# A change to a kernel

A Trainium2 kernel in raw Bass. Each change is traced through the code before it is run; then its result is given, and at the end why.

## The inputs

From the reference program:

~~~python
D_MODEL = 1024
BATCH = 1
SEQ = 512
DEPTH = 1
DEC_BATCH = 8
DEC_SEQ = 4
PAST_LEN = 1024
PAGE_SIZE = 128
HEAD_DIM = 64
N_Q_HEADS = 8
N_KV_HEADS = 2
Q_PER_KV = N_Q_HEADS // N_KV_HEADS
WINDOW = 128
ATTN_BLOCK = 128
ATTN_WIDTH = N_Q_HEADS * HEAD_DIM
KV_WIDTH = N_KV_HEADS * HEAD_DIM
CONV_WIDTH = D_MODEL // 4
CONV_K = 3
N_MEM = 256
N_MEM_HEADS = 4
MEM_WIDTH = N_MEM_HEADS * HEAD_DIM
MIX_WIDTH = ATTN_WIDTH + CONV_WIDTH + MEM_WIDTH
IN_WIDTH = ATTN_WIDTH + 2 * KV_WIDTH + 3 * CONV_WIDTH + MEM_WIDTH
N_EXPERTS = 32
TOP_K = 4
D_FF = D_MODEL
SWIGLU_LIMIT = 7.0
SWIGLU_ALPHA = 1.702
MOE_BLOCK = 128
EPS = 1e-5
ATTN_SCALE = HEAD_DIM ** -0.5
kernel_name = "hybrid_swa_shortconv_memxattn_moe_step"
_drawn_inputs = setup_inputs
def setup_inputs(seed: int = 0) -> dict:
    key = jax.random.key(seed)
    ks = jax.random.split(key, 24)
    f32 = jnp.float32
    win_len = min(WINDOW, PAST_LEN)
    def nrm(k, shape, scale):
        return jax.random.normal(k, shape, f32) * scale
    return {
        'x_prompt': nrm(ks[0], (BATCH, SEQ, D_MODEL), 1.0),
        'x_sample': nrm(ks[1], (DEC_BATCH, DEC_SEQ, D_MODEL), 1.0),
        'mem_prompt': nrm(ks[2], (BATCH, N_MEM, D_MODEL), 1.0),
        'cache_win_k': nrm(ks[3], (DEPTH, DEC_BATCH, win_len, N_KV_HEADS, HEAD_DIM), 1.0),
        'cache_win_v': nrm(ks[4], (DEPTH, DEC_BATCH, win_len, N_KV_HEADS, HEAD_DIM), 1.0),
        'state_conv': nrm(ks[5], (DEPTH, DEC_BATCH, CONV_K - 1, CONV_WIDTH), 1.0),
        'cache_mem_k': nrm(ks[6], (DEPTH, DEC_BATCH, N_MEM, N_MEM_HEADS, HEAD_DIM), 1.0),
        'cache_mem_v': nrm(ks[7], (DEPTH, DEC_BATCH, N_MEM, N_MEM_HEADS, HEAD_DIM), 1.0),
        'g_attn_norm': 1.0 + nrm(ks[8], (DEPTH, D_MODEL), 0.01),
        'w_in': nrm(ks[9], (DEPTH, D_MODEL, IN_WIDTH), D_MODEL ** -0.5),
        'conv_w': nrm(ks[10], (DEPTH, CONV_K, CONV_WIDTH), CONV_K ** -0.5),
        'attn_sinks': nrm(ks[11], (DEPTH, N_Q_HEADS), 0.5),
        'g_mem_norm': 1.0 + nrm(ks[12], (DEPTH, D_MODEL), 0.01),
        'w_mem_kv': nrm(ks[13], (DEPTH, D_MODEL, 2 * MEM_WIDTH), D_MODEL ** -0.5),
        'g_mix_out': 1.0 + nrm(ks[14], (DEPTH, MIX_WIDTH), 0.01),
        'w_out': nrm(ks[15], (DEPTH, MIX_WIDTH, D_MODEL), MIX_WIDTH ** -0.5),
        'g_ffn_norm': 1.0 + nrm(ks[16], (DEPTH, D_MODEL), 0.01),
        'w_router': nrm(ks[17], (DEPTH, D_MODEL, N_EXPERTS), D_MODEL ** -0.5),
        'b_router': nrm(ks[18], (DEPTH, N_EXPERTS), 0.01),
        'w_gate_up': nrm(ks[19], (DEPTH, N_EXPERTS, D_MODEL, 2 * D_FF), D_MODEL ** -0.5),
        'b_gate_up': nrm(ks[20], (DEPTH, N_EXPERTS, 2 * D_FF), 0.01),
        'w_down': nrm(ks[21], (DEPTH, N_EXPERTS, D_FF, D_MODEL), D_FF ** -0.5),
        'b_down': nrm(ks[22], (DEPTH, N_EXPERTS, D_MODEL), 0.01),
        'g_final': 1.0 + nrm(ks[23], (D_MODEL,), 0.01),
    }
def setup_inputs(seed=0):
    import zlib
    import numpy as np
    out = dict(_drawn_inputs(seed))
    spreads = {}
    factors = {'g_mem_norm': 2.885, 'b_gate_up': 8.0, 'b_down': 8.0, 'g_final': 5.795}
    for name, (base, spread) in spreads.items():
        noise = np.random.default_rng([zlib.crc32(name.encode()), seed]).standard_normal(out[name].shape)
        drawn = base * np.exp(spread * noise) if base else spread * noise
        out[name] = __import__('jax').numpy.asarray(drawn.astype(out[name].dtype))
    for name, factor in factors.items():
        out[name] = (out[name] * factor).astype(out[name].dtype)
    return out
~~~

## The kernel

This version passes the check below. Parts that the changes do not touch are left out, as marked.

~~~python
from contextlib import ExitStack
import numpy as np
import concourse.bass as bass
from concourse import mybir
F32 = mybir.dt.float32
F32R = mybir.dt.float32r
I32 = mybir.dt.int32
U32 = mybir.dt.uint32
ALU = mybir.AluOpType
ACT = mybir.ActivationFunctionType
AX = mybir.AxisListType
P = 128
# ... lines 13 to 17 left out
NTT = 5
# ... lines 19 to 21 left out
NE, TOPK = 32, 4
# ... lines 23 to 25 left out
ROWS = [P, P, P, P, NSM]
HALF = NT // 2
BIG = -1e30
CAP = 104
EXTRA = 20
FROM_TABLE = 10
# ... lines 32 to 82 left out
def build(nc, x_prompt, x_sample, mem_prompt, cache_win_k, cache_win_v, win_kT, mem_kT, cache_mem_v,
# ... lines 84 to 87 left out
    with ctx:
# ... lines 89 to 98 left out
        def sem(name):
            if name not in sems:
                sems[name] = ctx.enter_context(nc.semaphore(name))
            return sems[name]
# ... lines 103 to 127 left out
        flag_i = sb("flag_i", 1, I32)
        eid_i = sb("eid_i", EXTRA + 1, I32)
# ... lines 130 to 133 left out
        ident = c_("ident")
# ... lines 135 to 194 left out
        hot = view(area_r, a[0], [2, NTT, CAP])
        a[0] += 2 * NTT * CAP
        NVC = NE + EXTRA + 2
# ... lines 198 to 206 left out
        cnt = moe_buf([NE])
        nbig = max(NTT * TOPK, EXTRA) * NE
# ... lines 209 to 250 left out
        banks = [psum[:, i * 512:(i + 1) * 512] for i in range(8)]
# ... lines 252 to 256 left out
            return "ld_wo7" if t == 7 else ld_x(3 if t == 0 else 4)
        def x_bank(half):
# ... lines 259 to 264 stand in the diff
        def split(ap, n):
            return ap.rearrange("p (a b) -> p a b", a=n)
# ... lines 267 to 279 left out
        HALF_UNITS = [1 if kind in ("sswa", "smem") else 2 for kind, n, nh, w in UNITS]
# ... lines 281 to 333 left out
        def _(sp):
# ... lines 335 to 404 left out
            for j in range(NTT):
# ... lines 406 to 415 left out
                sp.dma_start(hn_tbl[j * P:j * P + ROWS[j], :], hnr[0:ROWS[j], j % 2, :]).then_inc(sem(f"st_hn{j % 2}"), 16)
            sp.wait_ge(sem("lg_pe"), NTT)
            sp.wait_ge(sem("sq_pe"), NTT)
            for par, n in ((0, 3), (1, 2)):
                sp.wait_ge(sem(f"st_h{par}"), 16 * n)
                sp.wait_ge(sem(f"st_hn{par}"), 16 * n)
            sp.wait_ge(sem("gathered"), 16)
            sp.wait_ge(sem("group_pe"), 2)
            for q in range(3, 6):
                load_chunk(0, q)
            sp.wait_ge(sem("route_ready"), 1)
            flag = sp.value_load(flag_i[0:1, 0:1], min_val=0, max_val=1)
# ... lines 428 to 446 left out
            for n in range(2 * UB):
                refills(n)
                if n == 2 * UB - 1:
                    sp.wait_ge(sem("table"), 16 * NTT * TOPK)
# ... lines 451 to 478 left out
            with sp.If(flag > 0):
                sp.wait_ge(sem("st_y"), 16 * NTT)
                sp.wait_ge(sem("ld_yl"), 16)
                e = sp.value_load(eid_i[0:1, 0:1], min_val=0, max_val=NE - 1)
# ... lines 483 to 487 left out
                with sp.Fori(0, EXTRA // UB) as it:
                    for u in range(UB):
                        n = it * UB + (NE + u)
                        e = sp.value_load(eid_i[0:1, bass.ds(it * UB + u, 1)], min_val=0, max_val=NE - 1)
                        refill(3, e, n * HALVES - 4)
                        refill(4, e, n * HALVES - 2)
                        f = sp.value_load(eid_i[0:1, bass.ds(it * UB + (u + 1), 1)], min_val=0, max_val=NE - 1)
# ... lines 495 to 501 left out
                sp.wait_ge(sem("w_used"), (NE + EXTRA) * HALVES + 2)
                sp.wait_ge(sem("w_low"), (NE + EXTRA) * HALVES + 4)
                for q in range(2):
                    sp.wait_ge(sem(f"chunk{q}"), 16 * (NE + EXTRA + 1))
                sp.dma_start(gfin, g_final.rearrange("(a n) -> a n", a=1).broadcast_to([P, D])).then_inc(sem("ld_gf"), 16)
                sp.wait_ge(sem("scattered"), (NE + EXTRA - 1) * 16)
# ... lines 508 to 511 left out
        def _(pool):
# ... lines 513 to 537 left out
            def bias_rows(n, part):
                pool.wait_ge(sem(("ld_vec_bias0", "ld_mem0_bias1", "ld_mem1_bias2")[part]), n * 16 + 32)
                if not isinstance(n, int):
# ... lines 541 to 552 left out
            for j in range(1, NTT):
# ... lines 554 to 558 left out
                if j == 1:
# ... lines 560 to 562 left out
                    nc.gpsimd.memset(posm, -1.0).then_inc(sem("rv_ready"), FROM_TABLE - 1)
# ... lines 564 to 571 left out
            def slots(n, k):
                if isinstance(n, int) and n < FROM_TABLE:
                    return
# ... lines 575 to 585 stand in the diff
                pool.reg_add(bound, none, CAP * NE - 1)
                for i in range(first, last):
                    n = ROWS[i // TOPK]
                    nc.gpsimd.indirect_dma_start(
                        slot_tbl[:, :], bass.IndirectOffsetOnAxis(ap=slot_i[0:n, i:i + 1].bitcast(U32), axis=0),
                        slot_row[0:n, i, :], None, bounds_check=bound, oob_is_err=False).then_inc(sem("table"), 16)
# ... lines 592 to 596 left out
            def gather(n, k, table=False):
                if not table:
                    pool.wait_ge(sem("idx_ready"), counted(n) + 1)
                pool.reg_add(bound, none, NT - 1)
                nc.gpsimd.indirect_dma_start(
                    xg[0:CAP, k % 2, :], None, hn_tbl[:, :],
                    bass.IndirectOffsetOnAxis(ap=idx_i[0:CAP, k % UB:k % UB + 1].bitcast(U32), axis=0),
                    bounds_check=bound, oob_is_err=False).then_inc(sem("gathered"), 16)
            def scatter(n, k):
                pool.wait_ge(sem("yrow_ready"), n * 2)
                wait(pool, "scattered", n * 16 - 16)
                pool.reg_add(bound, none, NT - 1)
                nc.gpsimd.indirect_dma_start(
                    y_tbl[:, :], bass.IndirectOffsetOnAxis(ap=idx_i[0:CAP, (k - 1) % UB:(k - 1) % UB + 1].bitcast(U32), axis=0),
                    yrow[0:CAP, (k - 1) % 2, :], None,
                    bounds_check=bound, oob_is_err=False, compute_op=ALU.add).then_inc(sem("scattered"), 16)
            def head(m):
                if m:
                    slots(m, 0)
                    gather(m, 0)
                    for part in range(3):
                        bias_rows(m, part)
                slots(m + 1, 1)
# ... lines 620 to 628 stand in the diff
                    scatter(n, k)
                if not last:
                    if overflow:
# ... lines 632 to 634 left out
                if table:
                    table_slots(n + 2, k + 2)
                if old or table:
# ... lines 638 to 644 stand in the diff
            gather(0, 0)
            pool.wait_ge(sem("gates_ready"), 3)
            head(0)
            pool.wait_ge(sem("route_ready"), 1)
            flag = pool.value_load(flag_i[0:1, 0:1], min_val=0, max_val=1)
            for par, n in ((0, 3), (1, 2)):
                pool.wait_ge(sem(f"st_h{par}"), 16 * n)
            for u in range(2 * UB):
                period(u, u)
            with pool.Fori(2, NE // UB - 1) as it:
                for u in range(UB):
                    period(it * UB + u, u, table=True)
            last_slots = bass.IndirectOffsetOnAxis(ap=idx_i[0:CAP, UB - 1:UB].bitcast(U32), axis=0)
            def rows_last(blocks, times):
                pool.wait_ge(sem("ld_gf"), 16 * times)
                pool.wait_ge(sem("scattered"), (blocks - 1) * 16)
                pool.reg_add(bound, none, NT - 1)
                nc.gpsimd.indirect_dma_start(yl[0:CAP, :], None, y_tbl[:, :], last_slots,
                                             bounds_check=bound, oob_is_err=False).then_inc(sem("ld_yl"), 16)
# ... lines 664 to 667 left out
            def last_store(times):
                pool.reg_add(bound, none, NT - 1)
# ... lines 670 to 673 left out
                nc.gpsimd.indirect_dma_start(y_out[:, :], last_slots, yl[0:CAP, :], None,
                                             bounds_check=bound, oob_is_err=False).then_inc(sem("st_last"), 16)
# ... lines 676 to 678 left out
            with pool.If(flag == 0):
                last_store(1)
            with pool.Else():
                head(NE)
                with pool.Fori(0, EXTRA // UB) as it:
                    for u in range(UB):
                        period(it * UB + (NE + u), u, overflow=True)
                rows_last(NE + EXTRA, 2)
                last_store(2)
        @block.scalar
        def _(ac):
# ... lines 690 to 738 left out
            def softmax_exp(i, part=0):
                kind, n, nh, w = UNITS[i]
                s, par, m = s_view(i), 8 * (i % 2), nh // HALF_UNITS[i]
                if part == 0:
# ... lines 743 to 745 left out
                    if kind in ("swa", "sswa"):
                        nc.scalar.activation(esum[:, par:par + nh], sarg[:, par:par + nh], ACT.Exp)
                for h in range(part * m, part * m + m):
                    src = s_psum(i)[:, h, :] if kind in ("mem", "smem") else s[:, h, :]
                    last = nc.scalar.activation(s[:, h, :], src, ACT.Exp, bias=negm[:, par + h:par + h + 1], scale=SCALE,
                                                accum_out=rsum[:, par + h:par + h + 1])
# ... lines 752 to 812 left out
            def h_square(j):
                n = ROWS[j]
                ac.wait_ge(sem("h_part"), 6 * (j + 1) if j < 4 else 26)
                wait(ac, f"st_hn{j % 2}", 16 * (j // 2))
# ... lines 817 to 928 left out
            def x_high(n):
                for half in range(2):
                    ac.wait_ge(sem("xg_pe"), n * 2 + (half + 1))
# ... lines 932 to 1004 left out
            for par, n in ((0, 3), (1, 2)):
                ac.wait_ge(sem(f"st_h{par}"), 16 * n)
                ac.wait_ge(sem(f"st_hn{par}"), 16 * n)
            for i in (10, 11, 12):
                high_part(-1, i, True)
            ac.wait_ge(sem("route_ready"), 1)
            flag = ac.value_load(flag_i[0:1, 0:1], min_val=0, max_val=1)
# ... lines 1012 to 1039 left out
        def _(dv):
            chain = [0]
            def link(ins):
                chain[0] += 1
                ins.then_inc(sem("dve_chain"), 1)
                dv.wait_ge(sem("dve_chain"), chain[0])
# ... lines 1046 to 1068 left out
            def x_low(r):
                cols = slice((r - 2) * P, (r - 2) * P + row_tile(r)[1])
                dv.wait_ge(sem("xh_ready"), r - 1)
                v.tensor_tensor(xl[:, :, cols], xT0[:, :, cols], xh[:, :, cols], ALU.subtract).then_inc(sem("xl_ready"), 1)
# ... lines 1073 to 1106 left out
            def scores(i):
                kind, n, nh, w = UNITS[i]
                s, par = s_view(i), 8 * (i % 2)
# ... lines 1110 to 1122 left out
                if kind in ("swa", "sswa"):
# ... lines 1124 to 1126 left out
                    v.tensor_tensor(sarg[:, par:par + nh], negm[:, par:par + nh], sink[:, sk], ALU.add).then_inc(sem("negm_ready"), 1)
                else:
                    v.tensor_scalar(negm[:, par:par + nh], mx[:, 0:nh], -SCALE, None, ALU.mult).then_inc(sem("negm_ready"), 1)
# ... lines 1130 to 1179 left out
            def square_sums(j):
                n, par = ROWS[j], j % 2
# ... lines 1182 to 1184 left out
                v.tensor_reduce(sqs[:, par, 1:3, 0:n], sq[:, 4:8, 0:n].rearrange("p (c t) n -> p c n t", c=2), AX.X, ALU.add).then_inc(sem("sq_sums"), 1)
# ... lines 1186 to 1196 left out
            def h_parts(j, xs):
                n, par = ROWS[j], j % 2
                if xs[0] == 0:
                    dv.wait_ge(sem("rs3_ready"), j + 1)
                    dv.wait_ge(sem(f"ld_xr{par}"), 16 * (j // 2 + 1))
                    wait(dv, f"st_h{par}", 16 * (j // 2))
                for x in xs:
# ... lines 1204 to 1207 left out
                    v.scalar_tensor_tensor(
                        out=hrow[0:n, par, cols], in0=ring_bank("part", j, x)[0:n, :], scalar=rs3[0:n, j * 3 + part:j * 3 + part + 1],
                        in1=xr[0:n, par, cols] if x % 3 == 0 else hrow[0:n, par, cols], op0=ALU.mult, op1=ALU.add).then_inc(sem("h_part"), 1)
# ... lines 1211 to 1220 left out
            def h_norm(j):
                n, par = ROWS[j], j % 2
# ... lines 1223 to 1225 left out
                v.scalar_tensor_tensor(out=hnr[0:n, par, :], in0=hrow[0:n, par, :], scalar=rsh[0:n, j:j + 1], in1=gffn[0:n],
                                       op0=ALU.mult, op1=ALU.mult).then_inc(sem("hn_ready"), 1)
            def h_norm_half(j, half):
                n, par, cols = ROWS[j], j % 2, slice(half * 512, (half + 1) * 512)
                dv.wait_ge(sem("rsh_ready"), j + 1)
                v.scalar_tensor_tensor(out=hnr[0:n, par, cols], in0=hrow[0:n, par, cols], scalar=rsh[0:n, j:j + 1], in1=gffn[0:n, cols],
# ... lines 1232 to 1267 left out
            def first_slots(j0, j1):
                return v.tensor_tensor(hot[:, 0, j0:j1, :], c_("slot").rearrange("p (o s) -> p o s", o=1).broadcast_to([P, j1 - j0, CAP]),
# ... lines 1270 to 1281 left out
            v.memset(eid_i[:, EXTRA:EXTRA + 1], 0).then_inc(sem("eid_zero"), 1)
# ... lines 1283 to 1368 left out
            places(NTT - 2, NTT, P)
            first_slots(NTT - 2, NTT).then_inc(sem("hot_ready"), 1)
# ... lines 1371 to 1376 stand in the diff
                v.tensor_tensor(hot[:, k % 2], c_("slot").rearrange("p (o s) -> p o s", o=1).broadcast_to([P, NTT, CAP]),
                                posm[:, :, bass.ds(n, 1)].broadcast_to([P, NTT, CAP]), ALU.is_equal).then_inc(sem("hot_ready"), 1)
# ... lines 1379 to 1385 stand in the diff
            def table_keys():
                link(v.tensor_scalar(key_base[:, :], c_("iota"), -1.0, float(TOP_KEY), ALU.mult, ALU.add))
# ... lines 1388 to 1404 left out
                    link(last)
            def low_part(n, i, last=False):
# ... lines 1407 to 1413 stand in the diff
            flag = dv.value_load(flag_i[0:1, 0:1], min_val=0, max_val=1)
            with dv.If(flag > 0):
                for par, n in ((0, 3), (1, 2)):
                    dv.wait_ge(sem(f"st_hn{par}"), 16 * n)
                c0 = chain[0]
                nb, ci, cx, t0 = (wk[:, r, 0:NE] for r in (9, 10, 11, 6))
                link(v.tensor_scalar(nb, cnt, CAP + 0.5, None, ALU.is_gt))
                for b in range(2, BLOCKS):
                    link(v.scalar_tensor_tensor(out=nb, in0=cnt, scalar=b * CAP + 0.5, in1=nb, op0=ALU.is_gt, op1=ALU.add))
# ... lines 1423 to 1430 left out
                sel, tmp, shf = (b[:, 0:EXTRA * NE].rearrange("p (i e) -> p i e", e=NE) for b in (big1, big2, big3))
                for i in range(EXTRA):
# ... lines 1433 to 1438 left out
                one = wk[:, 7, 0:EXTRA]
                link(v.tensor_reduce(one, sel, AX.X, ALU.add))
                link(v.tensor_scalar(one, one, -1.0, None, ALU.add))
                for j in range(NTT):
                    pj, gj = posm[:, j, NE:NE + EXTRA], gate[:, j, NE:NE + EXTRA]
                    pe_ = posm[:, j:j + 1, 0:NE].broadcast_to([P, EXTRA, NE])
# ... lines 1445 to 1448 left out
                    link(v.tensor_tensor(tmp, gate[:, j:j + 1, 0:NE].broadcast_to([P, EXTRA, NE]), sel, ALU.mult))
                    link(v.tensor_reduce(gj, tmp, AX.X, ALU.add))
                for i in range(EXTRA):
                    link(v.tensor_tensor(tmp[:, i, :], sel[:, i, :], c_("iota"), ALU.mult))
                link(v.tensor_reduce(one, tmp, AX.X, ALU.add))
                link(v.tensor_copy(eid_i[:, 0:EXTRA], one))
                link(gate_parts(P, 0, NTT, NE, NE + EXTRA))
                skipped = chain[0] - c0
            with dv.Else():
                v.memset(eid_i[:, 0:EXTRA], 0).then_inc(sem("dve_chain"), skipped)
            dv.wait_ge(sem("dve_chain"), chain[0])
            v.memset(mx, 0.0).then_inc(sem("route_ready"), 1)
            def x_low(n):
                for half in range(2):
                    hs = slice(half * 4, half * 4 + 4)
                    dv.wait_ge(sem("x_high"), n * 2 + (half + 1))
                    v.tensor_tensor(xL[:, hs, :], split(x_bank(half)[:, 0:4 * CAP], 4), xH[:, hs, :], ALU.subtract).then_inc(sem("x_low"), 1)
            def act_low(n, fh):
                hs = slice(fh * 4, fh * 4 + 4)
                dv.wait_ge(sem("act_high"), n * 2 + (fh + 1))
                v.tensor_tensor(aL[:, hs, :], split(banks[6 + fh][:, 0:4 * CAP], 4), aH[:, hs, :], ALU.subtract).then_inc(sem("act_low"), 1)
# ... lines 1470 to 1473 left out
            def swiglu(n, fh):
                m = n * 2 + fh
                u, g = up[0:CAP, fh, :], sg[0:CAP, fh, :]
                dv.wait_ge(sem("sig_ready"), m + 1)
                v.scalar_tensor_tensor(out=g, in0=banks[2 * fh][0:CAP, :], scalar=LIMIT, in1=g, op0=ALU.min, op1=ALU.mult).then_inc(sem("glu_made"), 1)
                dv.wait_ge(sem("glu_made"), m + 1)
                dv.wait_ge(sem("up_ready"), m + 1)
                v.scalar_tensor_tensor(out=u, in0=u, scalar=1.0, in1=g, op0=ALU.add, op1=ALU.mult).then_inc(sem("glu_ready"), 1)
            def head(m):
                if m:
                    for i in (10, 11):
# ... lines 1485 to 1498 stand in the diff
            def row_means(j, times):
                n = ROWS[j]
# ... lines 1501 to 1517 left out
            def last_rows(times):
                dv.wait_ge(sem("ld_yl"), 16 * times)
                dv.wait_ge(sem("w_used"), NE * HALVES + (times - 1) * (EXTRA * HALVES + 2))
# ... lines 1521 to 1527 left out
                v.scalar_tensor_tensor(out=ssl[0:CAP, 0:1], in0=ssl[0:CAP, 0:1], scalar=EPS, in1=ssl[0:CAP, 1:2],
                                       op0=ALU.add, op1=ALU.add).then_inc(sem("ssl_ready"), 1)
                dv.wait_ge(sem("rsl_ready"), 1)
# ... lines 1531 to 1537 stand in the diff
                    if i == 6:
                        clip_up(n, 1)
                        if not last:
                            x_low(n + 1)
                    if i == (7 if last else 9):
                        act_low(n, 1)
# ... lines 1544 to 1546 left out
                    if i == 10 and old:
                        slot_info(n + 2, k + 2)
                    if not last or i + 2 < 10:
# ... lines 1550 to 1567 stand in the diff
                        row_weights(1, 1)
            head(0)
            for u in range(2 * UB):
                period(u, u)
            with dv.Fori(2, NE // UB - 1) as it:
                for u in range(UB):
                    period(it * UB + u, u, table=True)
# ... lines 1575 to 1577 left out
            with dv.If(flag == 0):
                last_rows(1)
            with dv.Else():
                dv.wait_ge(sem("w_used"), NE * HALVES)
                head(NE)
                with dv.Fori(0, EXTRA // UB) as it:
                    for u in range(UB):
                        period(it * UB + (NE + u), u)
                dv.wait_ge(sem("gathered"), (NE + EXTRA + 2) * 16)
                row_means(2, 2)
                row_weights(0, 2)
                row_weights(1, 2)
                row_means(3, 2)
                row_means(4, 2)
                rows_final(2)
                last_rows(2)
        @block.tensor
        def _(pe):
            mm, tr = nc.tensor.matmul, nc.tensor.transpose
            def spare(count, bank, tile):
                for _ in range(count):
                    mm(bank[:, 0:P], tile, tile, start=True, stop=True)
            pe.wait_ge(sem("spare_bias_in"), 1)
            spare(8, banks[7], kvr[:, 0, 0:P])
            pe.wait_ge(sem("ld_cst"), 16)
            def rows_T(r):
# ... lines 1604 to 1609 left out
                for half in range(2):
                    for k in range(4):
                        kk = half * 4 + k
                        last = tr(banks[2 * (r % 2) + half][:, k * P:k * P + n], ap[:, kk * P:(kk + 1) * P], ident[0:n, 0:n])
                    last.then_inc(sem("xT_pe"), 1)
            def mem_kv(m, half):
                pe.wait_ge(sem(f"ld_wm{half}"), 16)
                for k in range(half * 4, half * 4 + 4):
                    last = mm(banks[4 + m][:, :], memT[:, k, m * P:(m + 1) * P], wm[:, k, :], start=(k == 0), stop=(k == KD - 1))
# ... lines 1619 to 1633 left out
            def mem_keys():
                pe.wait_ge(sem("mkv_ready"), 2)
                for m in range(2):
                    for c in range(2):
                        last = tr(banks[4][:, c * 256 + m * P:c * 256 + (m + 1) * P], mkv[:, m, c * P:(c + 1) * P], ident)
                last.then_inc(sem("mkv_pe"), 1)
            def z_half(t, half, ks=range(KD)):
# ... lines 1641 to 1647 left out
                for k in ks:
                    mm(bank, wh[:, k, :], xh[:, k, cols], start=(k == 0), stop=False)
                    mm(bank, wh[:, k, :], xl[:, k, cols], start=False, stop=False)
                    last = mm(bank, wl[:, k, :], xh[:, k, cols], start=False, stop=(k == KD - 1))
                if ks[-1] == KD - 1:
                    last.then_inc(sem("z_pe"), 1)
            def scores(i):
# ... lines 1655 to 1657 left out
                if kind == "swa":
# ... lines 1659 to 1661 left out
                    for t in range(4):
                        for g in range(2):
                            rows = slice(g * HD, (g + 1) * HD)
                            last = mm(swa_psum(n, g * 4 + t), zT[rows, t, n * P:(n + 1) * P],
                                      zT[rows, 8, (n + 1) * P - w:(n + 1) * P], start=True, stop=True)
                elif kind == "mem":
# ... lines 1668 to 1674 left out
                    for h in range(4):
                        rows = slice((h % 2) * HD, (h % 2 + 1) * HD)
                        last = mm(banks[S_BANK[i] + h % 2][:, (h // 2) * 256:(h // 2 + 1) * 256],
                                  zT[rows, 6 + h // 2, n * P:(n + 1) * P], mkT[rows, h // 2, :], start=True, stop=True)
                elif kind == "sswa":
                    pe.wait_ge(sem("ld_kc"), 32)
                    pe.wait_ge(sem("qbd_ready"), 1)
                    for r in range(2):
                        for b4 in range(4):
                            mm(banks[0][b4 * 32:(b4 + 1) * 32, r * 160:r * 160 + P], qbd[:, 4 * r + b4].rearrange("p v n -> p (v n)"),
                               kcT[:, 4 * r + b4, :], start=True, stop=True)
                    for r in range(2):
                        last = mm(banks[0][:, r * 160 + P:(r + 1) * 160], qbd[:, 4 * r:4 * r + 4].rearrange("p b v n -> p (b v n)"),
                                  zT[:, 8, NPR:NT], start=True, stop=True)
                else:
                    pe.wait_ge(sem("ld_mck"), 16)
                    pe.wait_ge(sem("qbd_ready"), 2)
                    for r in range(2):
                        for c in range(2):
                            for b4 in range(4):
                                last = mm(banks[2][b4 * 32:(b4 + 1) * 32, r * 256:(r + 1) * 256], mqbd[:, c, 4 * r + b4, :],
# ... lines 1696 to 1701 left out
            def probs_T(i, ks):
# ... lines 1703 to 1708 left out
                for k in ks:
# ... lines 1710 to 1712 left out
                    if kind == "swa":
                        g, half = (k, 1) if n == 0 else (k // 2, k % 2)
                        off = half * P if w == 256 else 0
                        for t in range(4):
                            last = tr(bank[:, t * P:(t + 1) * P], s[:, g * 4 + t, off:off + P], ident)
                    elif kind == "mem":
                        for x in range(4):
                            last = tr(bank[:, x * P:(x + 1) * P], s[:, k * 2 + x // 2, (x % 2) * P:(x % 2 + 1) * P], ident)
                    elif kind == "sswa":
                        for r in range(2):
                            tr(bank[:, r * P:(r + 1) * P], s[:, r, 0:P], ident)
                            last = tr(bank[0:32, 256 + r * P:256 + (r + 1) * P], s[:, r, P:160], ident)
                    else:
                        for r in range(2):
                            for half in range(2):
                                last = tr(bank[:, (2 * r + half) * P:(2 * r + half + 1) * P], s[:, r, half * P:(half + 1) * P], ident)
                    last.then_inc(sem("job_pe"), 1)
            def values(i):
# ... lines 1731 to 1734 left out
                if kind == "swa":
                    halves = [1] if n == 0 else [0, 1]
                    for g in range(2):
                        for half in halves:
                            last = mm(bank[g * HD:(g + 1) * HD, :], kvr[:, n - 1 + half, P + g * HD:P + (g + 1) * HD],
                                      pT[:, g * 2 + half, :], start=(half == halves[0]), stop=(half == 1))
                elif kind == "mem":
                    for h in range(4):
                        for half in range(2):
                            last = mm(bank[(h % 2) * HD:(h % 2 + 1) * HD, (h // 2) * P:(h // 2 + 1) * P],
                                      mkv[:, half, 256 + h * HD:256 + (h + 1) * HD], pT[:, h % 2, ((h // 2) * 2 + half) * P:((h // 2) * 2 + half + 1) * P],
                                      start=(half == 0), stop=(half == 1))
                elif kind == "sswa":
                    pe.wait_ge(sem("ld_kc"), 32)
                    for r in range(2):
                        for b4 in range(4):
                            col = (4 * r + b4) * 32
                            mm(bank[b4 * 32:(b4 + 1) * 32, r * P:(r + 1) * P], pT[:, 0, col:col + 32], vc[:, 4 * r + b4, :],
                               start=True, stop=False)
                        for b4 in range(4):
                            col = (4 * r + b4) * 32
                            last = mm(bank[b4 * 32:(b4 + 1) * 32, r * P:(r + 1) * P], pT[0:32, 1, col:col + 32], kvr[0:32, 4, P:256],
# ... lines 1757 to 1778 left out
            def kv_rows():
# ... lines 1780 to 1787 left out
                tr(banks[5][0:NSM, 256:384], zT[:, 8, NPR:NT], ident).then_inc(sem("vk_pe"), 1)
# ... lines 1789 to 1807 left out
            def group_squares():
                pe.wait_ge(sem("sq_sums"), NTT)
                bank = ring("ss", NTT - 1, 0)
                for g, c in enumerate((0, 0, 1, 2)):
                    last = mm(bank[g * NSM:(g + 1) * NSM, 0:1], sqs[:, 0, c, 0:NSM], c_("ones")[:, 0:1], start=True, stop=True)
                last.then_inc(sem("sq_pe"), 1)
            def group_part(half):
                bank = ring("group", NTT - 1, half)
                for t in range(2):
                    for g in range(4):
                        last = mm(bank[g * NSM:(g + 1) * NSM, :], zT[:, 2 * g + t, NPR:NT], wo[2 * g + t][:, half * 512:(half + 1) * 512],
                                  start=(t == 0), stop=(t == 1))
                last.then_inc(sem("group_pe"), 1)
            def group_sums():
                for half in range(2):
                    bank = ring("sum", NTT - 1, half)
                    pe.wait_ge(sem("group_out"), half + 1)
                    mm(bank[0:NSM, :], c_("eye2"), hrow[:, 0, half * 512:(half + 1) * 512], start=True, stop=True).then_inc(sem("sum_pe"), 1)
            def router_rows(j):
                n, par = ROWS[j], j % 2
                pe.wait_ge(sem("h_part"), 6 * (j + 1) if j < NTT - 1 else 6 * j + 2)
                for half in range(2):
                    bank = ring("hT", j, half)
                    for k in range(4):
                        kk = half * 4 + k
                        last = tr(bank[:, k * P:k * P + n], hrow[0:n, par, kk * P:(kk + 1) * P], ident[0:n, 0:n])
                    last.then_inc(sem("hT_pe"), 1)
            def router(j):
                n, par = ROWS[j], j % 2
                pe.wait_ge(sem("hT_ready"), 3 * j + 2)
                bank = ring("hT", j, 2)
                for t in range(2):
                    for g in range(4):
                        last = mm(bank[g * NE:(g + 1) * NE, 0:n], wr[:, 4 * t + g, :], hnT[:, par, 4 * t + g, 0:n], start=(t == 0), stop=(t == 1))
                last.then_inc(sem("hT_pe"), 1)
            def router_sums(j):
# ... lines 1844 to 1846 left out
                mm(bank[0:n, 0:NE], lgT[:, j % 2, 0:n], c_("eye2"), start=True, stop=True).then_inc(sem("lg_pe"), 1)
            def places(j):
# ... lines 1849 to 1851 left out
                last = mm(banks[0][:, j * NE:(j + 1) * NE], c_("tri"), chosen[:, j, :], start=(j == 0), stop=True, skip_group_check=True)
                last = mm(split(banks[0][:, (j + 1) * NE:(NTT + 1) * NE], NTT - j), c_("ones"),
# ... lines 1854 to 1917 left out
            for c in range(2):
                last = tr(banks[7][0:18, 256 + c * P:256 + (c + 1) * P], ul[:, c, :], ident)
# ... lines 1920 to 1973 left out
            spare(4, banks[1], ident)
            places(NTT - 1)
            spare(3, banks[1], ident)
            def info(n, k):
                pe.wait_ge(sem("hot_ready"), counted(n) + 1)
                from_all = isinstance(n, int) and n < FROM_TABLE
                if not from_all:
                    pe.wait_ge(sem("rv_ready"), n)
# ... lines 1982 to 1988 stand in the diff
                if isinstance(n, int) and n in (0, NE):
                    pe.wait_ge(sem("gcol_ready"), counted(n) + 1)
                if not isinstance(n, int) or n > 0:
                    pe.wait_ge(sem("act_low"), n * 2 - (0 if isinstance(n, int) and n == NE else 1))
                for half in range(2):
                    for q in range(4):
                        kk = half * 4 + q
                        last = tr(x_bank(half)[:, q * CAP:(q + 1) * CAP], xg[0:CAP, k % 2, kk * P:(kk + 1) * P], ident[0:CAP, 0:CAP])
                    last.then_inc(sem("xg_pe"), 1)
            def act_rows(n, fh, overflow=False):
                pe.wait_ge(sem("glu_ready"), n * 2 + (fh + 1))
# ... lines 2000 to 2006 stand in the diff
            def products(bank, high, low, wh, wl, stop):
                mm(bank, high, wh, start=False, stop=False, skip_group_check=True)
                mm(bank, low, wh, start=False, stop=False, skip_group_check=True)
                return mm(bank, high, wl, start=False, stop=stop, skip_group_check=True)
# ... lines 2011 to 2022 left out
            def down(n, i, last, middle=None):
                t = half_at(i, last)[1]
                f0 = (t - 8) * 2
                if f0 % 4 == 0:
                    pe.wait_ge(sem("act_low"), n * 2 + (f0 // 4 + 1))
# ... lines 2028 to 2035 left out
                        act_rows(n, 1)
                ins.then_inc(sem("w_used"), 1)
# ... lines 2038 to 2048 stand in the diff
                gate_up(n, 2, last, k)
                gate_up(n, 3, last, k)
                gate_up(n, 4, last, k)
                act_rows(n, 0, overflow)
# ... lines 2053 to 2057 left out
                down(n, 7, last, middle=last)
                if not last:
                    pe.wait_ge(sem("x_low"), n * 2 + 4)
# ... lines 2061 to 2067 stand in the diff
            pe.wait_ge(sem("hot_ready"), 1)
            for j in range(NTT):
                last = mm(banks[6][0:CAP, 416:418], hot[:, 0, j, :], rv_all[:, 0, j, 0:2], start=(j == 0), stop=(j == NTT - 1))
            last.then_inc(sem("pos_pe"), 1)
            spare(5, banks[1], ident)
            pe.wait_ge(sem("gates_ready"), 3)
            pe.wait_ge(sem("idx_ready"), 1)
# ... lines 2075 to 2092 stand in the diff
                head(NE)
                with pe.Fori(0, EXTRA // UB) as it:
                    for u in range(UB):
                        period(it * UB + (NE + u), u, overflow=True)
# ... lines 2097 to 2138 left out
~~~

## The check

Each version is built for the chip and then run in the instruction-level simulator with its race detector on. The run must end, and the outputs must be finite and agree with the reference within bounds. A version can fail by a data race, a semaphore race, a deadlock, NaN or inf, wrong values, a read of memory that it has not written, or a refusal by the build. The simulator fills memory that was never written with NaN and refuses most reads of bytes that still belong to an earlier tile.

## Change 1, to the kernel above

~~~diff
--- before.py
+++ after.py
@@ -259,6 +259,8 @@
             return banks[7 - half]
         def counted(n):
             return n if isinstance(n, int) and n < FROM_TABLE else n - (NE - FROM_TABLE)
+        def info_bank(n):
+            return banks[5] if isinstance(n, int) and n == 1 else banks[6]
         def wait(eng, name, value):
             if not isinstance(value, int) or value > 0:
                 eng.wait_ge(sem(name), value)
@@ -575,11 +577,11 @@
                 wait(pool, "info_pe", counted(n) - 1)
                 nc.gpsimd.tensor_copy(rv[:, k % 2], rv_all[:, bass.ds(n, 1)].rearrange("p o j c -> p (o j) c")).then_inc(sem("rv_ready"), 1)
                 pool.wait_ge(sem("rv_ready"), n)
-            for par, n in ((0, 3), (1, 2)):
-                pool.wait_ge(sem(f"st_hn{par}"), 16 * n)
             bound = pool.alloc_register("bound")
             pool.wait_ge(sem("eid_zero"), 1)
             none = pool.value_load(eid_i[0:1, EXTRA:EXTRA + 1], min_val=0, max_val=0)
+            for par, n in ((0, 3), (1, 2)):
+                pool.wait_ge(sem(f"st_hn{par}"), 16 * n)
             def table_rows(first, last):
                 pool.wait_ge(sem("ld_gffn"), 32)
                 pool.wait_ge(sem("slot_rows"), 1)
@@ -620,9 +622,10 @@
                 wait(pool, "w_used", (m - 1) * HALVES + 9)
                 gather(m + 1, 1)
                 if not m:
+                    gather(2, 2)
                     bias_rows(1, 0)
             def period(n, k, last=False, table=False, bare=False, overflow=False):
-                old = not (last or table or bare)
+                old = not (last or table or bare) and not (isinstance(n, int) and n == 0)
                 if old:
                     slots(n + 2, k)
                 if not isinstance(n, int) or n > 0:
@@ -638,7 +641,7 @@
                     gather(n + 2, k + 2, table)
                 if not last:
                     bias_rows(n + 1, 2)
-                if old and not overflow or table:
+                if old and not overflow or table or isinstance(n, int) and n == 0:
                     bias_rows(n + 2, 0)
                 if old and isinstance(n, int) and 2 <= n < 7:
                     table_rows(4 * (n - 2), 4 * (n - 1))
@@ -1371,6 +1374,7 @@
             gates(NTT - 2, NTT - 1, P, 2)
             dv.wait_ge(sem("pos_pe"), NTT + 1)
             v.tensor_scalar(idx_i[0:CAP, 0:1], banks[6][0:CAP, 416:417], float(NT), None, ALU.add).then_inc(sem("idx_ready"), 1)
+            link(v.tensor_copy(cnt, banks[0][:, 160:192]))
             gates(NTT - 1, NTT, NSM, 3)
             def hot_slots(n, k):
                 wait(dv, "info_pe", counted(n) - 1)
@@ -1379,7 +1383,7 @@
             def slot_info(n, k, again=True):
                 dv.wait_ge(sem("info_pe"), counted(n) + 1)
                 wait(dv, "scattered", n * 16 - 48)
-                info = banks[6][0:CAP, 416:420]
+                info = info_bank(n)[0:CAP, 416:420]
                 if again:
                     v.tensor_scalar(idx_i[0:CAP, k % UB:k % UB + 1], info[:, 0:1], float(NT), None, ALU.add).then_inc(sem("idx_ready"), 1)
                 v.tensor_reduce(gcol[0:CAP, k % UB:k % UB + 1], info[:, 2:4], AX.X, ALU.add).then_inc(sem("gcol_ready"), 1)
@@ -1407,7 +1411,6 @@
                 t = half_at(i, last)[1]
                 dv.wait_ge(sem("w_high"), place(n, i) + 1)
                 v.tensor_tensor(low_w(t), raw_w(t), high_w(i), ALU.subtract).then_inc(sem("w_low"), 1)
-            link(v.tensor_copy(cnt, banks[0][:, 160:192]))
             link(v.tensor_reduce(wk[:, 9, 0:1], cnt, AX.X, ALU.max))
             link(v.tensor_scalar(wk[:, 9, 1:2], wk[:, 9, 0:1], CAP + 0.5, None, ALU.is_gt))
             link(v.tensor_copy(flag_i[:, :], wk[:, 9, 1:2]))
@@ -1485,14 +1488,20 @@
                         low_part(m - 1, i, True)
                 if not m:
                     slot_info(0, 0, again=False)
+                    hot_slots(1, 1)
                     low_part(m - 1, 10, True)
-                else:
-                    hot_slots(m, 0)
-                    slot_info(m, 0)
+                    slot_info(1, 1)
+                    x_low(0)
+                    low_part(m - 1, 11, True)
+                    low_part(m - 1, 12, True)
+                    hot_slots(2, 0)
+                    low_part(m - 1, 13, True)
+                    slot_info(2, 2)
+                    return
+                hot_slots(m, 0)
+                slot_info(m, 0)
                 hot_slots(m + 1, 1)
                 x_low(m)
-                if not m:
-                    low_part(m - 1, 11, True)
                 low_part(m - 1, 12, True)
                 low_part(m - 1, 13, True)
                 slot_info(m + 1, 1)
@@ -1531,7 +1540,7 @@
                 v.scalar_tensor_tensor(out=yl[0:CAP, :], in0=yl[0:CAP, :], scalar=rsl[0:CAP, 0:1], in1=gfin[0:CAP],
                                        op0=ALU.mult, op1=ALU.mult).then_inc(sem("yl_ready"), 1)
             def period(n, k, last=False, table=False, bare=False):
-                old = not (last or table or bare)
+                old = not (last or table or bare) and not (isinstance(n, int) and n == 0)
                 for i in range(10 if last else HALVES):
                     if i == 2:
                         clip_up(n, 0)
@@ -1550,18 +1559,18 @@
                         low_part(n, i + 2, last)
                     if i == 0 and old:
                         hot_slots(n + 2, k)
+                    if i == 2:
+                        swiglu(n, 0)
+                    if i == 4:
+                        act_low(n, 0)
+                    if i == 6:
+                        swiglu(n, 1)
                     if isinstance(n, int) and n == 0 and i == 4:
                         table_keys()
                     if isinstance(n, int) and n == 0 and i == 8:
                         table_tops()
                     if isinstance(n, int) and n == 1 and i in (1, 4, 7, 10):
                         table_gates(i // 3)
-                    if i == 2:
-                        swiglu(n, 0)
-                    if i == 4:
-                        act_low(n, 0)
-                    if i == 6:
-                        swiglu(n, 1)
                     if last and i == 6:
                         row_means(2, 1)
                         row_weights(0, 1)
@@ -1982,7 +1991,7 @@
                 wait(pe, "gcol_ready", counted(n))
                 for j in range(NTT):
                     pick = rv_all[:, n, j, :] if from_all else rv[:, k % 2, j, :]
-                    last = mm(banks[6][0:CAP, 416:420], hot[:, k % 2, j, :], pick, start=(j == 0), stop=(j == NTT - 1))
+                    last = mm(info_bank(n)[0:CAP, 416:420], hot[:, k % 2, j, :], pick, start=(j == 0), stop=(j == NTT - 1))
                 last.then_inc(sem("info_pe"), 1)
             def x_rows(n, k):
                 pe.wait_ge(sem("gathered"), n * 16 + 16)
@@ -2000,7 +2009,7 @@
                 if fh == 0 and overflow:
                     pe.wait_ge(sem("gcol_ready"), counted(n + 2))
                 elif fh == 0:
-                    pe.wait_ge(sem("gcol_ready"), min(n + 2, FROM_TABLE) if isinstance(n, int) else FROM_TABLE)
+                    pe.wait_ge(sem("gcol_ready"), min(max(n + 2, 3), FROM_TABLE) if isinstance(n, int) else FROM_TABLE)
                 for q in range(4):
                     last = tr(banks[6 + fh][:, q * CAP:(q + 1) * CAP], up[0:CAP, fh, q * P:(q + 1) * P], ident[0:CAP, 0:CAP])
                 last.then_inc(sem("act_pe"), 1)
@@ -2038,11 +2047,19 @@
             def head(m):
                 if m:
                     info(m, 0)
+                else:
+                    info(1, 1)
+                    spare(9, banks[1], ident)
                 x_rows(m, 0)
+                if not m:
+                    spare(10, banks[4], ident)
                 pe.wait_ge(sem("x_low"), m * 2 + 2)
                 gate_up(m - 1, 10, True, 0)
                 gate_up(m - 1, 11, True, 0)
-                info(m + 1, 1)
+                if m:
+                    info(m + 1, 1)
+                else:
+                    info(2, 0)
             def period(n, k, last=False, table=False, bare=False, overflow=False):
                 gate_up(n, 0, last, k)
                 gate_up(n, 1, last, k)
@@ -2061,7 +2078,7 @@
                     gate_up(n, 8, last, k + 1)
                     act_rows(n, 1)
                     gate_up(n, 9, last, k + 1)
-                    if not (table or bare):
+                    if not (table or bare or isinstance(n, int) and n == 0):
                         info(n + 2, k)
                 down(n, 8 if last else 10, last)
                 down(n, 9 if last else 11, last)
@@ -2075,18 +2092,18 @@
             for j in range(NTT):
                 last = mm(banks[6][0:CAP, 416:420], hot[:, 0, j, :], rv_all[:, 0, j, :], start=(j == 0), stop=(j == NTT - 1))
             last.then_inc(sem("info_pe"), 1)
-            spare(8, banks[1], ident)
-            pe.wait_ge(sem("route_ready"), 1)
-            flag = pe.value_load(flag_i[0:1, 0:1], min_val=0, max_val=1)
             for q in range(6):
                 last = mm(banks[q][0:CAP, :], hot[:, 0, 0, :], rv_all.rearrange("p n j c -> p (n j c)")[:, 0:512], start=True, stop=True)
             last.then_inc(sem("pos_pe"), 1)
+            spare(8, banks[1], ident)
             head(0)
             for u in range(2 * UB):
                 period(u, u)
             with pe.Fori(2, NE // UB - 1) as it:
                 for u in range(UB):
                     period(it * UB + u, u, table=True)
+            pe.wait_ge(sem("route_ready"), 1)
+            flag = pe.value_load(flag_i[0:1, 0:1], min_val=0, max_val=1)
             for u in range(UB):
                 period(NE - UB + u, u, u == UB - 1, u < 2, u == 2)
             with pe.If(flag > 0):
~~~

### Trace

1. Hunks in order.
 - `info_bank` sends block 1's info to `banks[5]`.
 - Pool's `st_hn` waits move below the `none` load.
 - Pool's `head(0)` gains `gather(2, 2)`. Its `period(0)` loses it and keeps `bias_rows(2, 0)`.
 - The `cnt` copy from `banks[0][:, 160:192]` moves ahead of `gates(NTT - 1, ...)`.
 - `slot_info` reads `info_bank(n)`.
 - DVE's `head(0)` is reordered and takes block 2's hot and info work.
 - DVE's `period(0)` drops its slot work, and the table work moves behind swiglu and act_low.
 - PE's info writes `info_bank(n)`.
 - `act_rows` waits for `gcol_ready` of at least 3.
 - PE's `head(0)` moves `info(1, 1)` to its front and gains 9 spares in bank 1, 10 spares in bank 4 and `info(2, 0)`.
 - PE's `period(0)` drops info.
 - The six matmuls into banks 0 to 5 move ahead of the 8 spares, and the `route_ready` wait and flag load move behind the loop.

2. Pool waits. The `none` load reads `eid_i[0, EXTRA]` after `eid_zero`, and the `st_hn` waits still precede `gather(0, 0)`. The gather of `hn_tbl` therefore stays behind 48 and 32. Closed.

3. Does the early fill of bank 0 overtake the count read? DVE waits for `pos_pe` NTT+1, then runs `link(v.tensor_copy(cnt, banks[0][:, 160:192]))`. `link` waits for that copy's completion before the gates call with argument 3. PE waits for `gates_ready` 3 before the fill. The read is ordered before the fill.

4. Does the fill meet the overflow branch? It reads `rv_all` columns 0:512. With 5 tiles times 4 values, or 20 per block, that is blocks 0 to 25. The branch calls `gate_parts` for blocks 32 to 51. There is no overlap. PE's flag is loaded after `route_ready` and before its first use, so that closes too.

5. Semaphores in the new head.
 - PE's block 0 info gives `info_pe` 1. DVE's `slot_info(0)` gives `gcol_ready` 1, and `hot_slots(1, 1)` gives `hot_ready` 2.
 - `info(1, 1)` needs `hot_ready` 2 and `gcol_ready` 1, and gives `info_pe` 2.
 - `slot_info(1, 1)` needs `info_pe` 2 and gives `idx_ready` 2 and `gcol_ready` 2.
 - PE transposes block 0, and `x_low(0)` follows `x_high`. The weight pieces 10, 11, 12 and 13 keep their order.
 - `info(2, 0)` needs `hot_ready` 3 and `gcol_ready` 2. DVE reaches `hot_slots(2, 0)` without waiting for that info.
 - `slot_info(2, 2)` then needs `info_pe` 3 and gives `gcol_ready` 3.
 No cycle appears in the printed lines.

6. Is `hot[:, 0]` overwritten while the fill reads it? `hot_slots(2, 0)` itself waits only for `info_pe` 1, raised before the fill. DVE has already waited for `info_pe` 2 in `slot_info(1, 1)`. The Trainium skill's TensorE page says that matmuls complete in program order, so the six fills are done. Closed by that earlier wait.

7. Is `xg` slot 0 overwritten too soon by `gather(2, 2)`? It waits for `idx_ready` 3. That follows `info_pe` 3, and PE issues `info(2, 0)` after `x_rows(0)`. Ordered TensorE completion closes this. Index column 2 is separate from columns 0 and 1.

8. Bank 6 holds block 0's info, then block 0's transposes, then block 2's info. `x_rows(0)` waits for `gcol_ready` 1. `info(2, 0)` follows the `x_low` wait. `act_rows(0, 0)` waits for `max(2, 3)` = 3, so `slot_info(2)` has read bank 6 first. Block 1's info in bank 5 is read before `gcol_ready` 2, which PE awaits before `info(2, 0)`.

9. Later trips. In `period(1)`, `hot_slots(3, 1)` waits for `info_pe` 2, which has been reached, and gives `hot_ready` 4. `info(3)` needs 4. Periods 2 to 7 keep their formulas. The loop starts at `it` = 2, block 8, with its lines unchanged. `head(NE)` keeps the order of its old m > 0 path. `table_keys` and the gates are still linked on DVE in the same relative order. Closed.

10. What are the six fills for? They cover `[0:CAP, :]` of all six non-transpose banks with `start=True`, then raise `pos_pe` to NTT+2. Every call in `products` uses `start=False, skip_group_check=True`. `swiglu` reads `banks[2 * fh]` directly as the gate value, so bias must already be in the bank. Two mechanisms fit: a bias matmul with `start=True` in `gate_up`, or a ScalarE seed written into a bank whose bits the fill set. The body of `gate_up` (2011 to 2022) and most of the ScalarE block are left out.

11. Under the second mechanism, do the moved spares matter? `spare` is `mm(bank[:, 0:P], tile, tile, start=True, stop=True)`. Formerly `spare(8, banks[1], ident)` preceded the fills. Now 8 and then 9 run in bank 1 after `pos_pe` NTT+2, and 10 run in bank 4. The PSUM page says a `first_mm` matmul clears the bits of the whole 2 KiB bank in the quadrants written and sets only its own columns. Columns 128:512 of banks 1 and 4 would be left clear, and in bank 5 all but 416:420. A seed there would later be overwritten instead of added to.

12. Ordering of such a seed: `pos_pe` NTT+2 is raised by the last fill, ahead of every spare. An engine released by it could write bank 1 while PE's spares write the same bank and quadrants. The printed lines do not show whether such a seed waits for the end of the spares. The PSUM page calls that a collision. Under the first mechanism, PE order makes the spares harmless.

13. Which mechanism is likelier? Full-width fills with a completion increment, placed after all bank 1 spares in the passing code, fit bits being prepared for another engine's seed. The pool's `bias_rows` also fits rows made for a bias matmul. The printed lines do not decide it.

14. Weighing. The head's slot, index and gather hand-offs close, the riskiest being `gather(2, 2)`, closed by `info(2, 0)` following `x_rows(0)`. The open fault is the `start=True` traffic placed behind the fills in banks 1, 4 and 5. If those banks are seeded outside PE, an unordered bank access is met first and lost bias second. The forecast leans slightly to the race, with considerable room for a pass.

Verdict before the run: it fails with a data race (chance of passing: 45 in 100).

### Result

The version failed with a semaphore race.

~~~text
SemaphoreRace: Pool (I-1432) increments semaphore 142:gathered from 16 to 32 and is not ordered after SP (I-162)'s wait for it >= 16, which can be met by Pool (I-1428) (incremented it to 16) and also by this update: on hardware the wait may pass after either.
~~~

## Trying a fix

SP's wait for `gathered` >= 16 counts `gather(0, 0)`; Pool's next increment, 16 to 32, is `gather(1, 1)`. That gather waits only for `idx_ready` 2. Before the change PE ran `info(1, 1)` after `x_rows(0)`, which awaits `gathered` 16. The change puts `info(1, 1)` ahead of `x_rows(0)`, so `idx_ready` 2 proves neither SP's wait nor the first gather's completion. The same slip follows: `gather(2, 2)` waits for `idx_ready` 3 from `info(2, 0)`, behind `x_rows(0)` but ahead of `x_rows(1)`, whose wait is 32. Each gather therefore has to follow its predecessor's full count. Waits in Pool's `head(0)` serve SP's and PE's waits alike and keep the early info. From block 3 on, info follows the preceding `x_rows` again.

~~~diff
--- before.py
+++ after.py
@@ -621,6 +621,9 @@
                 slots(m + 1, 1)
                 wait(pool, "w_used", (m - 1) * HALVES + 9)
+                if not m:
+                    pool.wait_ge(sem("gathered"), 16)
                 gather(m + 1, 1)
                 if not m:
+                    pool.wait_ge(sem("gathered"), 32)
                     gather(2, 2)
                     bias_rows(1, 0)
~~~

Increments to 32 and 48 now follow the completed increments that the waits for 16 and 32 count, which is enough even where SP has not passed its wait. Each new wait needs only gathers already issued, so no cycle appears. The remaining risk is the one of steps 11 and 12: spares and info behind the six fills in banks 1, 4 and 5 may meet a seed from left-out lines. Chance of passing: 62 in 100.

The patched version passed the check.

The run confirms that ordered gathers satisfy the check; the second wait was not tested alone, and the patched version was not run on a chip. The patch cures the fault. It gives up any overlap between the first three gathers. "Each gather therefore has to follow its predecessor's full count" is too strong: following every wait on that count would also do. The place of `x_rows(1)`, and with it the order of info and `x_rows` from block 3 on, rests on left-out lines.

## Why change 1 failed

The rule: an increment that a wait did not count is safe when it is ordered after that wait, or after the increments that it counted. The message reports that the first order is missing. Before the change the second one held for SP's wait as well: `info(1, 1)` followed `x_rows(0)`, whose wait for `gathered` 16 put `gather(1, 1)` after the increments of `gather(0, 0)`.

On hardware two DMAs in flight on one semaphore can fill a count early, as the Trainium skill's DMA page says, so `x_rows(0)` could transpose stale `xg` rows.

The trace in hindsight. Step 5 gave `idx_ready` 2 without following it to `gather(1, 1)` or recounting `gathered`. Step 7 tested only the `xg` slot and the index column for `gather(2, 2)`, not its count. No step visited SP's `sp.wait_ge(sem("gathered"), 16)`. The printed `.then_inc(sem("gathered"), 16)` and PE's `pe.wait_ge(sem("gathered"), n * 16 + 16)`, beside `info(1, 1)` now ahead of `x_rows(m, 0)`, would have shown two gathers in flight on one count. Step 14's "the head's slot, index and gather hand-offs close" was therefore false.

Steps 11 to 13 weighed a bank collision that rests on an assumed ScalarE seed, and step 14 made it the forecast. The patched version leaves the fills, the spares of banks 1 and 4 and the info in bank 5 where they are, and it passes, so the check does not find that fault. The trace never established it.

To carry over. When a change lets a later increment of a semaphore come sooner, recount every wait on that semaphore, on all engines. For each wait that does not count the increment, ask whether the increment is still ordered after the wait or after the increments that the wait counts; either is enough.
